# A change to a kernel

A Trainium2 kernel in Tile. Each change is traced through the code before it is run; then its result is given, and at the end why.

## The inputs

From the reference program:

~~~python
D_MODEL = 1024
BATCH = 1
SEQ = 1024
DEPTH = 1
CHUNK = 64
N_ATTN_HEADS = 8
HEAD_DIM = 64
ATTN_WIDTH = N_ATTN_HEADS * HEAD_DIM
CONV_GROUPS = 8
CONV_WIDTH_CH = 512
CONV_K = 3
Q_BLOCK = 128
FFN_HIDDEN = int(math.ceil(8 * D_MODEL / 3 / 256) * 256)
RMS_EPS = 1e-6
_COLS = [ATTN_WIDTH, ATTN_WIDTH, ATTN_WIDTH, N_ATTN_HEADS,
         CONV_WIDTH_CH, CONV_WIDTH_CH, CONV_WIDTH_CH,
         D_MODEL, D_MODEL]
IN_COLS = sum(_COLS)
_SPLITS = list(np.cumsum(_COLS)[:-1])
kernel_name = "hybrid_shortconv_fox_sandwich_block"
_drawn_inputs = setup_inputs
def setup_inputs(seed: int = 0) -> dict:
    key = jax.random.key(seed)
    ks = jax.random.split(key, 12)
    f32 = jnp.float32
    def nrm(k, shape, fan_in):
        return jax.random.normal(k, shape, f32) * (fan_in ** -0.5)
    def gain(k):
        return 1.0 + 0.05 * jax.random.normal(k, (DEPTH, D_MODEL), f32)
    return {
        "x": jax.random.normal(ks[0], (BATCH, SEQ, D_MODEL), f32),
        "norm_mix_pre": gain(ks[1]),
        "norm_mix_post": gain(ks[2]),
        "w_in": nrm(ks[3], (DEPTH, D_MODEL, IN_COLS), D_MODEL),
        "b_f": 2.0 + 0.5 * jax.random.normal(ks[4], (DEPTH, N_ATTN_HEADS), f32),
        "conv_w": nrm(ks[5], (DEPTH, CONV_K, CONV_WIDTH_CH), CONV_K),
        "w_branch": nrm(ks[6], (DEPTH, 2, ATTN_WIDTH, D_MODEL), ATTN_WIDTH),
        "w_out": nrm(ks[7], (DEPTH, D_MODEL, D_MODEL), D_MODEL),
        "norm_ffn_pre": gain(ks[8]),
        "norm_ffn_post": gain(ks[9]),
        "w_gate_up": nrm(ks[10], (DEPTH, D_MODEL, 2 * FFN_HIDDEN), D_MODEL),
        "w_down": nrm(ks[11], (DEPTH, FFN_HIDDEN, D_MODEL), FFN_HIDDEN),
    }
def setup_inputs(seed=0):
    import zlib
    import numpy as np
    out = dict(_drawn_inputs(seed))
    spreads = {}
    factors = {}
    for name, (base, spread) in spreads.items():
        noise = np.random.default_rng([zlib.crc32(name.encode()), seed]).standard_normal(out[name].shape)
        drawn = base * np.exp(spread * noise) if base else spread * noise
        out[name] = __import__('jax').numpy.asarray(drawn.astype(out[name].dtype))
    for name, factor in factors.items():
        out[name] = (out[name] * factor).astype(out[name].dtype)
    return out
~~~

## The kernel

This version passes the check below. Parts that the changes do not touch are left out, as marked.

~~~python
from collections import defaultdict, deque
from contextlib import ExitStack
from types import SimpleNamespace
import concourse.bass as bass
import concourse.tile as tile
from concourse import mybir
from concourse.masks import make_identity, make_upper_triangular
from concourse._compat import with_exitstack
F32 = mybir.dt.float32
F32R = mybir.dt.float32r
AF = mybir.ActivationFunctionType
ALU = mybir.AluOpType
PSUM = bass.MemoryType.PSUM
DRAM = bass.MemoryType.DRAM
P = 128
S = 1024
D = 1024
KT = D // P
ST = S // P
NC = 512
H = 8
HD = 64
AW = 512
FH = 2816
NF = FH // P
NK = NF // 2
NG = (NK + 1) // 2
EPS = 1e-6
BIG = 1e30
C_Q, C_K, C_V = 0, 512, 1024
C_GB, C_GC, C_HC = 1544, 2056, 2568
C_GATE_C, C_GATE_A = 3080, 4104
VF = AW + H
HV = VF // 2
TAIL = 4
NPRE = 11
# ... lines 37 to 54 left out
):
# ... lines 56 to 59 left out
        def __init__(self, name):
            self.name, self.engine = name, getattr(bass_nc, name)
        def __getattr__(self, name):
            def call(*args, **kw):
                ins = getattr(self.engine, name)(*args, **kw)
                if self.name in strict[0] and ins is not None:
                    tc.keep_in_program_order(ins)
                return ins
            return call
# ... lines 69 to 78 left out
    def pool(name, bufs=1, side="left", space=None):
        kw = dict(name=name, bufs=bufs)
        if space is not DRAM:
            kw["reuse_waits"] = "tile"
        if space is not None:
            kw["space"] = space
        else:
            kw["side"] = side
        stack = ExitStack()
        ctx.callback(stack.close)
        return stack.enter_context(tc.tile_pool(**kw)), stack.close
    def f32(ap):
        return ap.bitcast(F32)
    def add(o, a, b):
        nc.vector.tensor_tensor(o, a, b, op=ALU.add)
    def sub(o, a, b):
        nc.vector.tensor_tensor(o, a, b, op=ALU.subtract)
    def mul(o, a, b):
        nc.vector.tensor_tensor(o, a, b, op=ALU.mult)
    def pinned(call, *names):
        was, strict[0] = strict[0], names
        call()
        strict[0] = was
    def ahead(call, by=80):
        with tc.high_priority(offset=by):
            call()
    def copy(o, a):
        nc.scalar.activation(o, a, AF.Copy)
    def split(hi, lo, src):
        copy(hi, src)
        sub(lo, src, f32(hi))
    def mm3(ps, a, b, start, stop, **kw):
        ah, al = a
        bh, bl = b
        nc.tensor.matmul(ps, ah, bh, start=start, stop=False, **kw)
        nc.tensor.matmul(ps, ah, bl, start=False, stop=False, **kw)
        nc.tensor.matmul(ps, al, bh, start=False, stop=stop, **kw)
    cpool, _ = pool("const")
    stat, _ = pool("stat", 4, side="right")
    stat.tile([P, 56], F32, name="pad", bufs=1)
    dpool, _ = pool("dram", space=DRAM)
    c_dram = dpool.tile([H, S], F32, name="c_dram")
    v_dram = dpool.tile([S, AW], F32, name="v_dram")
    x2_dram = dpool.tile([S, D], F32, name="x2_dram")
    qk_dram = [dpool.tile([2, P, S], F32, name=f"qk_dram{j}") for j in range(4)]
    ya_dram = [dpool.tile([P, S], F32, name=f"ya_dram{m}") for m in range(4)]
    a_dram = {
        o: [dpool.tile([2, P, NC], F32, name=f"a_dram{o}{g}") for g in range(NG)]
        for o in ("A11", "A12", "A22", "S1", "S2", "S3", "S4")
    }
    pre_dram = [dpool.tile([2, P, NC], F32, name=f"pre_dram{f}") for f in range(NPRE)]
    ri_dram = [dpool.tile([2, S], F32, name=f"ri_dram{j}") for j in range(4)]
    wo_dram = dpool.tile([4, 4, P, 2, NC], F32, name="wo_dram")
    sg_dram = [dpool.tile([2, P, S], F32, name=f"sg_dram{d}") for d in range(8)]
    cw = cpool.tile([P, 4, 4], F32, name="cw")[:, :3, :]
    bf = cpool.tile([P, 2 * H], F32, name="bf")[:, :H]
    ff = cpool.tile([P, ST, H], F32, name="ff")
    ident = cpool.tile([P, P], F32, name="ident")
    make_identity(bass_nc, ident)
    tri = cpool.tile([P, P], F32, name="tri")
    make_upper_triangular(bass_nc, tri)
    ones = cpool.tile([P, P], F32, name="ones")
    nc.vector.memset(ones, 1.0)
    mask = cpool.tile([P, P], F32, name="mask")
    def bcast_row(row, p, **kw):
        g = p.tile([P, row.shape[-1]], F32, **kw)
        nc.sync.dma_start(g, row.partition_broadcast(P))
        return g
    def st_tile(name, w=1):
        return stat.tile([P, w], F32, tag=name, name=name)
    def rms_scale(ssq, rest=None, tile_=st_tile, w=1):
        return rms_finish(*rms_root(ssq, rest, tile_, w), tile_, w)
    def rms_root(ssq, rest=None, tile_=st_tile, w=1):
        va, sq = (tile_(n, w) for n in ("va", "sq"))
        eps = EPS if rest is None else rest
        nc.vector.tensor_scalar(va, ssq, 1.0 / D, eps, op0=ALU.mult, op1=ALU.add)
        if rest is None:
            nc.scalar.activation(sq, va, AF.Sqrt)
        else:
            nc.scalar.activation(sq, ssq, AF.Sqrt, scale=1.0 / D, bias=rest)
        return va, sq
    def rms_finish(va, sq, tile_=st_tile, w=1):
        r0 = tile_("r0", w)
        nc.vector.reciprocal(r0, sq)
        t0, r1 = (tile_(n, w) for n in ("t0", "r1"))
        if w == 1:
            nc.vector.scalar_tensor_tensor(t0, r0, va, r0, op0=ALU.mult, op1=ALU.mult)
        else:
            mul(t0, r0, va)
            mul(t0, t0, r0)
        nc.vector.tensor_scalar(t0, t0, -0.5, 1.5, op0=ALU.mult, op1=ALU.add)
        mul(r1, r0, t0)
        return r1
    zp, z_close = pool("z", side="right")
    def z_tile(name, dt=F32, w=S):
        return zp.tile([P, S], dt, tag="z", name=name, bufs=2)[:, :w]
    h_pool, h_close = pool("h1", side="right")
    def h_pair(name, shape):
        return [h_pool.tile(shape, F32R, name=f"{name}{t}") for t in "hl"]
# ... lines 178 to 184 left out
    ap.tile([P, 32], F32, name="pad")
# ... lines 186 to 188 left out
    def load_x(st):
        xt = ax.tile([P, D], F32, tag="x", name="xt", bufs=3)
        nc.sync.dma_start(xt, x2d[st * P : (st + 1) * P, :])
        return xt
    wrs = []
    def vf_tile(tag="vf", dt=F32):
        return ap.tile([P, VF + 8], dt, tag=tag, name=tag, bufs=6)[:, :VF]
    def wv_tile():
        k = len(wrs)
        wrs.append(
            ax.tile([P, VF], F32, tag="wr", name="wr", bufs=4) if k < 4 else vf_tile()
        )
    def load_wv(k):
        nc.sync.dma_start(wrs[k], win[k * P : (k + 1) * P, C_V : C_V + VF])
    strict[0] = engines
    ap.tile([P, D], F32, tag="hn", name="room", bufs=2)
# ... lines 205 to 207 left out
    gm = ax.tile([P, D], F32, name="gm")
# ... lines 209 to 221 left out
    wvh, wvl = (
        av.tile([P, KT, 2, HV + 12], F32R, name=n)[:, :, :, :HV] for n in ("wvh", "wvl")
    )
    spin = psa.tile([P, 4, P], F32, tag="mm", name="spin")
    for _ in range(33):
        nc.tensor.transpose(spin[:, 0, :], ident, ident)
    def split_wv(k, halves="hl"):
        wr = wrs[k].rearrange("p (n c) -> p n c", n=2)
        if "h" in halves:
            copy(wvh[:, k], wr)
        if "l" in halves:
            sub(wvl[:, k], wr, f32(wvh[:, k]))
    def norm_sum(st):
        xt = xq.popleft()
        hn = ap.tile([P, D], F32, tag="hn", name="hn", bufs=2)
        ssq = st_tile("ssq")
        nc.scalar.activation(hn, xt, AF.Square, accum_out=ssq)
        return xt, hn, ssq
    def norm_rest(st, xt, hn, rs):
        for c in (n1, n2) if st < 2 else (slice(0, D),):
            nc.vector.scalar_tensor_tensor(
                hn[:, c], xt[:, c], rs, gm[:, c], op0=ALU.mult, op1=ALU.mult
            )
        if st + 3 < ST:
            xq.append(load_x(st + 3))
        return hn
    def norm(st):
        xt, hn, ssq = norm_sum(st)
        return norm_rest(st, xt, hn, rms_scale(ssq))
    hraw = ah.tile([P, KT, NC], F32, name="hraw")
    def turned(hn, q):
        tp = psa.tile([P, 4, P], F32, tag="mm", name="tp")
        for k in range(4):
            kt = 4 * q + k
            nc.tensor.transpose(tp[:, k, :], hn[:, kt * P : (kt + 1) * P], ident)
        return tp
    def upper(st, tps):
        ss = slice(st * P, (st + 1) * P)
        ops = [tuple(t[:, :, ss] for t in b) for b in (hB11, hB21)]
        def rest():
            for q in range(2):
                copy(hraw[:, 4 * q : 4 * q + 4, ss], tps[q])
        return ops, rest
# ... lines 265 to 280 left out
        def rest():
            t12, t34 = (
                z_tile(n).rearrange("p (t k s) -> p t k s", t=2, k=4) for n in ("t12", "t34")
            )
            sub(t12[:, 0], b12, hraw[:, 0:4, ss])
            sub(t12[:, 1], tps[1], t12[:, 0])
            sub(t34[:, 0], tps[1], b12)
            sub(t34[:, 1], hraw[:, 4:8, ss], t12[:, 1])
            split(*(t[:, :, :, ss] for t in hT12), t12)
            split(*(t[:, :, :, ss] for t in hT34), t34)
        return [(b12h, b12l), bot], rest
    def w0_tiles():
        return [
            w0.tile([P, KT, P], dt, tag=n, name=n, bufs=1)
            for n, dt in (("r0", F32), ("h0", F32R), ("l0", F32R))
        ]
    PASSES = dict(hh=(0, wvh), lh=(1, wvh), hl=(0, wvl))
    def v_bank():
        return psa.tile([P, 2, NC], F32, tag="pv", name="pv", bufs=2)
    def v_mm(pv, ops, k, which, start=False, stop=False):
        half, w = PASSES[which]
        for n in range(2):
            nc.tensor.matmul(
                pv[:, n, :HV], ops[k // 4][half][:, k % 4, :], w[:, k, n, :],
                start=start, stop=stop,
            )
    def v_out(st, pv):
        vs = av.tile([P, VF + 8], F32, tag="vs", name="vs", bufs=2)[:, :VF]
        copy(vs.rearrange("p (n c) -> p n c", n=2), pv[:, :, :HV])
        nc.gpsimd.dma_start(v_dram[st * P : (st + 1) * P, :], vs[:, :AW])
        return lambda: add(ff[:, st, :], vs[:, AW:VF], bf)
# ... lines 312 to 326 left out
    def high(op, tp):
        copy(op[0], tp)
    def low(op, tp):
        sub(op[1], tp, f32(op[0]))
# ... lines 331 to 351 left out
    def v0(k, which, **kw):
        v_mm(pv0, op0, k, which, **kw)
# ... lines 354 to 383 left out
    def v1(k, which, **kw):
        v_mm(pv1, op1, k, which, **kw)
# ... lines 386 to 404 left out
    strict[0] = ("vector", "scalar")
    for st in range(2, ST):
        ops, rest = cur
        if st + 1 < ST:
            cur = turn(st + 1, hn)
        if st + 2 < ST:
            hn = norm(st + 2)
        if st == 2:
# ... lines 413 to 416 left out
        if st == 3:
# ... lines 418 to 420 left out
            )
        if st + 3 == ST:
            ax_close()
            w0, w0_close = pool("w0", side="right")
            r0, h0, l0 = w0_tiles()
            nc.sync.dma_start(r0, win[:, C_Q : C_Q + P].rearrange("(k p) m -> p k m", p=P))
            split(h0, l0, r0)
        if st + 1 == ST:
            strict[0] = ("vector", "scalar")
        v_tile(st, ops, rest if st + 1 == ST else None)
        if st + 1 < ST:
            rest()
        if st > 2:
# ... lines 434 to 439 left out
    def flat(t):
        return t.rearrange("p a b -> p (a b)")
    def kblk(t):
        return t.rearrange("p (a b) -> p a b", b=P)
    def wtile(tag, bufs, dt=F32, shape=(P, KT, P)):
        return wpool.tile(list(shape), dt, tag=tag, name=tag, bufs=bufs)
    def raw_t():
        return wtile("raw", 3)
    def hi_t():
        return wtile("hi", 4, F32R)
    def lo_t():
        return wtile("lo", 3, F32R)
    def s4_t():
        return wtile("s4", 1, F32, (P, 4, P))
    def s4h_t():
        return wtile("s4h", 2, F32R, (P, 4, P))
    def s4l_t():
        return wtile("s4l", 2, F32R, (P, 4, P))
    def kmaj(src):
        return src.rearrange("(k p) m -> p k m", p=P)
    LO, UP = slice(0, 4), slice(4, 8)
    def prep_first(src1, there=None):
        if there is None:
            r1 = raw_t()
            nc.sync.dma_start(r1, kmaj(src1))
            h1, l1 = hi_t(), lo_t()
            split(h1, l1, r1)
        else:
            r1, h1, l1 = there
        return dict(A11=(h1[:, LO], l1[:, LO]), A12=(h1[:, UP], l1[:, UP])), r1
# ... lines 470 to 492 left out
    def prep_pair(src1, src2):
        w, r1 = prep_first(src1)
        return {**w, **prep_rest(src2, r1)}
    def prep_rest_alone(src1, src2):
        r1 = raw_t()
        nc.sync.dma_start(r1, kmaj(src1))
        return prep_rest(src2, r1, True)
    def bank(psp, name):
        return psp.tile([P, NC], F32, tag="mm", name=name)
    def prod(ps, w, b, first):
        (ah, al), (bh, bl) = w, b
        kw = {} if first else dict(skip_group_check=True)
        for k in range(4):
            mm3(
                ps,
                (ah[:, k, :], al[:, k, :]),
                (bh[:, k, :], bl[:, k, :]),
                first and k == 0,
                k == 3,
                **kw,
            )
    def t_(tmp, name):
        return tmp.tile([P, NC], F32, tag=name, name=name)
    def strassen_firsts(ws, hb, psp, tmp):
        b1s = [bank(psp, "b1") for _ in ws]
        p1s = [t_(tmp, "c21") for _ in ws]
        for w, b1, p1 in zip(ws, b1s, p1s):
            prod(b1, w["A11"], hb[B11], True)
            copy(p1, b1)
        for w, b1 in zip(ws, b1s):
            prod(b1, w["A12"], hb[B21], False)
        return list(zip(b1s, p1s))
# ... lines 525 to 550 left out
    class Pairs:
        def __init__(self, srcs, prep=None):
            self.srcs = deque(srcs)
            self.q = deque()
            self.prep = prep or prep_pair
        def more(self):
            if self.srcs and len(self.q) < 2:
                self.q.append(self.prep(*self.srcs.popleft()))
        def get(self, more=True):
            while more and len(self.q) < 2 and self.srcs:
                self.more()
            return self.q.popleft()
    t0_, t0_close = pool("att0")
    pp, pp_close = pool("p", 2)
    pst, pst_close = pool("pst", space=PSUM)
    psm, psm_close = pool("psm", 6, space=PSUM)
    def wcols(c0):
        return win[:, c0 : c0 + P]
    jobs = [("qk", j, C_Q + j * P, C_K + j * P) for j in range(4)]
    for m in (0, 2):
        for i in (m, m + 1):
            jobs.append(("z", i, C_GC + i * P, C_HC + i * P))
        jobs.append(("gb", m, C_GB + m * P, C_GB + (m + 1) * P))
    jobs += [("gate", d, C_GATE_C + d * P, C_GATE_A + d * P) for d in range(8)]
    pairs = Pairs([(wcols(a), wcols(b)) for _, _, a, b in jobs[2:]])
    def forget_sums():
        tmp = s4_t().rearrange("p a b -> p (a b)").rearrange("p (n s h) -> n p s h", n=8, s=ST)
        names = ["na", "ea", "u1", "ln", "d1", "ru", "logf", "pre"]
        def ft(name):
            return tmp[names.index(name)]
        na = ft("na")
        nc.vector.scalar_tensor_tensor(na, ff, -1.0, ff, op0=ALU.mult, op1=ALU.min)
        ea = ft("ea")
        nc.scalar.activation(ea, na, AF.Exp)
        u1 = ft("u1")
        nc.vector.tensor_scalar(u1, ea, 1.0, None, op0=ALU.add)
        ln = ft("ln")
        nc.scalar.activation(ln, u1, AF.Ln)
        d1 = ft("d1")
        nc.vector.tensor_scalar(d1, u1, -1.0, None, op0=ALU.add)
        sub(d1, ea, d1)
        ru = ft("ru")
        nc.vector.reciprocal(ru, u1)
        mul(d1, d1, ru)
        add(ln, ln, d1)
        logf = ft("logf")
        nc.vector.scalar_tensor_tensor(logf, ff, 0.0, ln, op0=ALU.min, op1=ALU.subtract)
        pre = ft("pre")
        nc.gpsimd.memset(pre[:, 0, :], 0.0)
        for st in range(1, ST):
            add(pre[:, st, :], pre[:, st - 1, :], logf[:, st - 1, :])
        return logf, pre
    def forget_store(logf, pre):
        cps = bank(psm, "cps")[:, : ST * H].rearrange("p (s h) -> p s h", s=ST)
        nc.tensor.matmul(cps, tri, logf, start=True, stop=False)
        nc.tensor.matmul(cps, ones, pre, start=False, stop=True)
        cs_ = t0_.tile([P, H, ST], F32, name="cs_")
        copy(cs_, cps.rearrange("p s h -> p h s"))
        return cs_
    def forget_turn(cs_):
        ctp = bank(psm, "ctp")[:, :P]
        nc.tensor.transpose(ctp[: H * ST, :], cs_.rearrange("p h s -> p (h s)"), ident)
        cT = t0_.tile([H * ST, P], F32, name="cT")
        copy(cT, ctp[: H * ST, :])
        nc.gpsimd.dma_start(c_dram.rearrange("h (s p) -> (h s) p", p=P), cT)
    def cb_of(j, e, again=False):
        key = j, e, again
        if key not in cbs:
            p = t1 if j % 2 and not again else t0_
            cbs[key] = bcast_row(c_dram[2 * j + e], p, tag="cb", name="cb", bufs=2)
        return cbs[key]
    cbs, qks, stacks, vs_, rsums = {}, {}, {}, {}, {}
    def k_load(j):
        kl = flat(lo_t()) if j % 2 else z_tile("kl", F32R)
        nc.sync.dma_start(f32(kl), qk_dram[j][1])
        qks[j] = [None, kl]
    def q_load(j):
        qks[j][0] = flat(raw_t()) if j else z_tile("q0")
        nc.sync.dma_start(qks[j][0], qk_dram[j][0])
    def qk_tiles(j):
        stacks[j] = flat(hi_t()), flat(lo_t()), flat(hi_t()), qks[j][1]
    def split_q(j, c):
        qq, (qh, ql, _, _) = qks[j][0], stacks[j]
        nc.scalar.activation(qh[:, c], qq[:, c], AF.Copy, scale=-0.125)
        return lambda: nc.vector.scalar_tensor_tensor(
            ql[:, c], qq[:, c], -0.125, f32(qh[:, c]), op0=ALU.mult, op1=ALU.subtract
        )
    def split_k(j, c):
        _, _, kh, kl = stacks[j]
        copy(kh[:, c], f32(kl[:, c]))
        if c.stop == S:
            return lambda: sub(kl, f32(kl), f32(kh))
    def load_v(j):
        if j:
            t = t1.tile([P, ST, P], F32, tag="v", name="v", bufs=2)
        else:
            t = z_tile("v0").rearrange("p (s c) -> p s c", c=P)
        nc.sync.dma_start(
            t, v_dram[:, j * P : (j + 1) * P].rearrange("(s p) c -> p s c", p=P)
        )
        vs_[j] = t
    def qk(j, i):
        qh, ql, kh, kl = stacks[j]
        n = (i + 1) * P
        wide = n > NC
        sps = [pss.tile([P, 2, NC], F32, tag="S", name="sp", bufs=2) for _ in range(1 + wide)]
        parts = [(0, n // 2), (n // 2, n)] if wide else [(0, n)]
        qi = slice(i * P, (i + 1) * P)
        for b, (k0, k1) in enumerate(parts):
            for x, (q_, k_) in enumerate(((qh, kh), (qh, kl), (ql, kh))):
                for e in range(2):
                    r = slice(e * HD, (e + 1) * HD)
                    out_ = sps[e][:, b] if wide else sps[0][:, e]
                    nc.tensor.matmul(
                        out_[:, : k1 - k0], q_[r, qi], k_[r, k0:k1],
# ... lines 666 to 668 left out
    def groups(t):
        rows_ = steps[t][1]
        if len(rows_) == 1:
            return [[(rows_[0], 0)], [(rows_[0], 1)]]
        return [[(i, 0), (i, 1)] for i in rows_]
    def row_of(j, i, e):
        return cb_of(j, e, j == 3 and i > 3)
    def mask_of(t, i):
        j = steps[t][0]
        for e in range(2):
            c = row_of(j, i, e)[:, i * P : (i + 1) * P]
            nc.gpsimd.tensor_tensor(c, c, mask, op=ALU.add)
    def p_tile(t, e):
        if (t, e) not in ps_:
            if t == 1:
                ps_[t, e] = flat(wtile("sx", 1) if e else raw_t())
            else:
                ps_[t, e] = (t1 if t % 2 else t0_).tile([P, S], F32, tag="p", name="pt", bufs=2)
        return ps_[t, e]
    def p_cols(t, i, e):
        o = sum(x + 1 for x in steps[t][1] if x > i) * P
        return p_tile(t, e)[:, o : o + (i + 1) * P]
    def row_max(t, i, e):
        j = steps[t][0]
        n = (i + 1) * P
        sp, b = sps[t, i][e]
        cb = row_of(j, i, e)
        pt, nm = p_cols(t, i, e), st_tile("nm")
        if n <= NC:
            args = pt, sp[:, b, :n], cb[:, :n]
        else:
            args = (
                pt.rearrange("p (b k) -> p b k", b=2),
                sp[:, :, : n // 2],
                cb[:, :n].rearrange("p (b k) -> p b k", b=2),
            )
        nc.vector.tensor_tensor_reduce(
            *args, 1.0, 3e38, op0=ALU.add, op1=ALU.min, accum_out=nm
        )
        nms[t, i, e] = nm
    def expo(t, i, e):
        c = e * ST + i
        pt = p_cols(t, i, e)
        nc.scalar.activation(
            pt, pt, AF.Exp, bias=nms.pop((t, i, e)), scale=-1.0,
            accum_out=rsums[steps[t][0]][:, c : c + 1],
        )
    def turn_bank(t, e, half, engine):
        n = sum(i + 1 for i in steps[t][1])
        ks = range(4 * half, min(4 * half + 4, n))
        if not ks:
            return
        if (t, e) not in ptTs:
            ptTs[t, e] = (
                t1.tile([P, ST, P], F32, tag="pT", name="ptT", bufs=4)
                if t
                else raw_t()
            )
        tps = pss.tile([P, 4, P], F32, tag="T", name="tps", bufs=2)
        for k in ks:
            nc.tensor.transpose(
                tps[:, k - ks[0], :], ps_[t, e][:, k * P : (k + 1) * P], ident
            )
        o, a = ptTs[t, e][:, ks[0] : ks[-1] + 1, :], tps[:, : len(ks), :]
        def drain():
            if engine == "ACT":
                copy(o, a)
            else:
                nc.vector.tensor_copy(o, a)
        return drain
    steps = [(j, r) for j in range(3) for r in ((7,), (6,), (5,), (4,), (3, 2), (1, 0))]
    steps += [(3, r) for r in ((3, 2), (1, 0), (7,), (6,), (5,), (4,))]
    NU = len(steps)
    sps, nms, ps_, ptTs = {}, {}, {}, {}
    def step_qk(t):
        j, rows_ = steps[t]
        if j not in rsums:
            rsums[j] = t0_.tile([P, 4 * ST], F32, tag="rsum", name="rsum", bufs=2)[:, : 2 * ST]
        for i in rows_:
            sps[t, i] = qk(j, i)
    def last_pair(w):
        ma, mb = (pst.tile([P, NC], F32, tag=t, name=t) for t in ("ma", "mb"))
        def pr(ps, a, b, first):
            prod(ps, w[a], h1b[b], first)
        c21, c12, c22, c11 = (t_(pp, n) for n in ("c21", "c12", "c22", "so"))
        all_ = slice(0, S)
        mask_of(0, 7)
        nc.scalar.activation(warm, ones[:, 0:1], AF.Exp)
        pr(ma, "A11", B11, True)
        copy(c21, ma)
        pr(mb, "A12", B21, True)
        qk_tiles(0)
        lows = split_q(0, all_), split_k(0, all_)
        add(c11, c21, mb)
        for low in lows:
            low()
        load_v(0)
        pr(ma, "S2", T2, True)
        add(c12, c21, ma)
        pr(mb, "S1", T1, True)
        add(c22, c21, mb)
        step_qk(0)
        row_max(0, 7, 0)
        expo(0, 7, 0)
        row_max(0, 7, 1)
        expo(0, 7, 1)
        mask_of(1, 6)
# ... lines 776 to 794 left out
    def wo_load(n):
        k, c = divmod(n, 4)
        r, h, l = w0_tiles()
        for slot, (row, half) in enumerate(((k, 1), (k, 0), (4 + k, 0), (4 + k, 1))):
            c0 = half * NC + c * P
            pinned(
# ... lines 801 to 805 left out
        def cut():
            for o, a, b in ((4, 0, 1), (5, 3, 4), (6, 3, 0), (7, 2, 5)):
                sub(r[:, o], r[:, a], r[:, b])
            split(h[:, 4:], l[:, 4:], r[:, 4:])
        def store():
            for hl, t in enumerate((h, l)):
                nc.scalar.dma_start(
                    wo_dram[:, k, :, hl, c * P : (c + 1) * P].rearrange("o p m -> p o m"),
                    f32(t[:, 4:]),
                )
        return cut, store
    side = {}
    def do(f, *args):
        return lambda: f(*args)
# ... lines 820 to 823 left out
    for ij, (kind, j, _, _) in enumerate(jobs):
# ... lines 825 to 834 left out
        if ij < 2:
            if ij == 0:
                r1 = raw_t()
                nc.sync.dma_start(r1, kmaj(wcols(jobs[1][2])))
                t0_.tile([P, S], F32, tag="p", name="room", bufs=2)
                h1, l1 = (
                    kblk(t0_.tile([P, S], F32R, tag="cb", name=n, bufs=2)) for n in ("h1", "l1")
# ... lines 842 to 867 left out
        if kind == "qk":
            so = pp.tile([P, NC], F32, tag="so", name="so")
# ... lines 870 to 877 left out
        elif kind == "gb":
            for m, parts in ((j, (c11, c12)), (j + 1, (c21, c22))):
                zt = zts.pop(m)
                for n in range(2):
                    o = n * NC
                    ot = pp.tile([P, NC], F32, tag="so", name="ot")
# ... lines 884 to 897 left out
        else:
            so = c11
            strict[0] = ()
            if ij < len(jobs) - 1:
                so = pp.tile([P, NC], F32, tag="so", name="so")
# ... lines 903 to 915 left out
    um = um_pool.tile([P, KT, S], F32, name="um")
    yb_pool, yb_close = pool("yb", side="right")
    yb = yb_pool.tile([P, 4, S], F32, name="yb")
    tp_, tp_close = pool("att3")
    def halves_of(n):
        return [
            tp_.tile([P, 4, NC], F32R, tag=f"y{t}{n}", name=f"y{t}{n}", bufs=1) for t in "hl"
        ]
    ya2 = [halves_of(n) for n in range(2)]
    def sg_tile():
        return tp_.tile([P, NC], F32, tag="sg", name="sg", bufs=4)
    t1, t1_close = pool("att1")
    strict[0] = engines
    yas = {}
    def load_ya(n, m):
        yr = (wtile("sx", 1) if (n, m) == (1, 0) else raw_t()).rearrange(
            "p (m a) b -> p m (a b)", m=2
        )
        for x in range(2):
            nc.sync.dma_start(yr[:, x], ya_dram[m + x][:, (n1, n2)[n]])
            yas[n, m + x] = yr[:, x]
    def halve(hi, lo, src):
        copy(hi, src)
        return lambda: sub(lo, src, f32(hi))
    def split_ya(n, m):
        yh, yl = ya2[n]
        return halve(yh[:, m, :], yl[:, m, :], yas.pop((n, m)))
    was, sgs = {}, {}
    def load_wa(d):
        was[d] = s4_t()
        nc.sync.dma_start(
            was[d], w_branch[0, 0][:, d * P : (d + 1) * P].rearrange("(k p) m -> p k m", p=P)
        )
    def load_sg(d):
        for n, ns in enumerate((n1, n2)):
            sgs[d, n] = sg_tile()
            nc.sync.dma_start(sgs[d, n], sg_dram[d][0][:, ns])
    def split_wa(d):
        wh, wl = s4h_t(), s4l_t()
        r, was[d] = was[d], (wh, wl)
        return halve(wh, wl, r)
    def branch_a(d, n, psp, tag):
        ns = (n1, n2)[n]
        ps = psp.tile([P, NC], F32, tag=tag, name="pba")
        wh, wl = was[d]
        for k in range(4):
            mm3(
                ps, (wh[:, k, :], wl[:, k, :]), (ya2[n][0][:, k, :], ya2[n][1][:, k, :]),
                k == 0, k == 3,
            )
            yield None if k < 3 else lambda: mul(um[:, d, ns], sgs[d, n], ps)
    FILL = [(d, n) for n in range(2) for d in range(2)]
    FILL += [(d, n) for d in range(2, 6) for n in range(2)] + [(6, 0)]
    def filler():
        for d, n in FILL:
            yield from branch_a(d, n, pst, "mb")
    invs, rbs = {}, {}
    def inverse(j):
        invs[j] = st_tile("ri", 2 * ST)
        nc.vector.reciprocal(invs[j], rsums[j])
    def inverse_rows(j, psp, tag, bufs=1):
        tr = psp.tile([P, 4, P], F32, tag=tag, name="tr", bufs=bufs)[: 2 * ST, 0, :]
        nc.tensor.transpose(tr, invs[j], ident)
        def drain():
            rT = t1.tile([2 * ST, P], F32, tag="rT", name="rT", bufs=2)
            nc.vector.tensor_copy(rT, tr)
            for e in range(2):
                nc.sync.dma_start(
                    ri_dram[j][e].rearrange("(i p) -> i p", p=P), rT[e * ST : (e + 1) * ST, :]
                )
            rb = rbs[j] = tp_.tile([P, S], F32, tag="rb", name="rb", bufs=1)
            for e in range(2):
                nc.sync.dma_start(
                    rb[e * HD : (e + 1) * HD, :], ri_dram[j][e].partition_broadcast(HD)
                )
        return drain
    po = [None]
    def pv_pair(t):
        j, rows_ = steps[t]
        k0 = 0
        for i in rows_:
            if i % 4 == 3:
                po[0] = pst.tile([P, 4, P], F32, tag="ma", name="po")
            for k in range(i + 1):
                for e in range(2):
                    nc.tensor.matmul(
                        po[0][e * HD : (e + 1) * HD, i % 4, :],
                        vs_[j][:, k, e * HD : (e + 1) * HD],
                        ptTs[t, e][:, k0 + k, :],
                        start=(k == 0),
                        stop=(k == i),
                    )
            k0 += i + 1
            if i % 4 == 0:
                copy(
                    yb[:, j, i * P : (i + 4) * P].rearrange("p (a b) -> p a b", a=4),
                    po[0],
                )
    def divide(j, n):
        ns = (n1, n2)[n]
        mul(yb[:, j, ns], yb[:, j, ns], rbs[j][:, ns])
    fill = filler()
    units = {7: 2, 8: 2, 9: 4, 10: 4, 11: 4}
    units |= {12: 3, 13: 1, 14: 2, 15: 2, 16: 4, 17: 4}
    units |= {18: 2, 19: 2, 20: 3, 21: 1, 22: 2, 23: 2, 24: 4, 25: 4}
    wbr = {}
    wbh, wbl = [], []
    def load_kv(j):
        cb_of(j, 0)
        cb_of(j, 1)
        k_load(j)
        load_v(j)
    def load_wb(k):
        wbr[k] = flat(wtile("sx", 1) if k == 3 else raw_t())
        nc.sync.dma_start(wbr[k], w_branch[0, 1][k * P : (k + 1) * P, :])
    def split_wb(k):
        wbh.append(flat(hi_t()))
        wbl.append(z_tile("wbl", F32R) if k == 1 else flat(lo_t()))
        return halve(wbh[k], wbl[k], wbr[k])
    cuts, at = defaultdict(list), defaultdict(list)
    for j, k1_, k2_, q1_, q2_ in ((1, 2, 3, 4, 5), (2, 10, 10, 10, 11), (3, 14, 15, 16, 17)):
        cuts[k1_] += [do(qk_tiles, j), do(split_k, j, n1)]
        cuts[k2_].append(do(split_k, j, n2))
        cuts[q1_].append(do(split_q, j, n1 if j == 3 else n2))
        cuts[q2_].append(do(split_q, j, n2 if j == 3 else n1))
    for t, n, m in (
        (6, 0, 0), (6, 0, 1), (7, 0, 2), (7, 0, 3), (8, 1, 0), (9, 1, 1), (9, 1, 2), (9, 1, 3),
    ):
        cuts[t].append(do(split_ya, n, m))
    for d, t in enumerate((6, 8, 11, 13, 17, 20, 23, 25)):
        cuts[t].append(do(split_wa, d))
    for k, t in enumerate((20, 22, 24, 25)):
        cuts[t].append(do(split_wb, k))
    at[2].append(do(q_load, 1))
    for t, j in ((7, 2), (13, 3)):
        at[t] += [do(load_kv, j), do(q_load, j)]
    for t, n, m in ((2, 0, 0), (3, 0, 2), (3, 1, 0), (6, 1, 2)):
        at[t].append(do(load_ya, n, m))
    for d, t in enumerate((2, 6, 8, 11, 13, 17, 20, 23)):
        at[t].append(do(load_wa, d))
    for d, t in enumerate((3, 6, 10, 11, 15, 17, 21, 24)):
        at[t].append(do(load_sg, d))
    at[18] += [do(cb_of, 3, 0, True), do(cb_of, 3, 1, True)]
    for k in range(4):
        at[19].append(do(load_wb, k))
    rows = {9: 0, 14: 1, 20: 2}
    for t, j in rows.items():
        at[t - 1].append(do(inverse, j))
        for n in range(2):
            at[t + 2 + n].append(do(divide, j, n))
    load_kv(1)
    for t in range(2, NU + 2):
        turned = None
        now = groups(t) if t < NU else ([], [])
        back = t - 1 if t <= NU else None
        wide = back and sum(i + 1 for i in steps[back][1]) > 6
        if t < NU:
            step_qk(t)
        if t > 6:
            pv_pair(t - 2)
        if t in rows:
            turned = inverse_rows(rows[t], pst, "mb")
        if t == NU + 1:
            turned = inverse_rows(3, pss, "T", 2)
        if back:
            da = turn_bank(back, 0, 0, "ACT")
            db = turn_bank(back, 0, 1, "DVE")
            da()
        if t <= 6:
            pv_pair(t - 2)
        for i, e in now[0]:
            row_max(t, i, e)
        if t < NU and len(steps[t][1]) > 1:
            mask_of(t, steps[t][1][1])
        if turned:
            turned()
        if back and db:
            db()
        for i, e in now[0]:
            expo(t, i, e)
        if t == NU:
            inverse(3)
        lows = [f for f in (g() for g in cuts.pop(t, ())) if f]
        muls = [m for m in (next(fill, None) for _ in range(units.get(t, 0))) if m]
        if back:
            dc = turn_bank(back, 1, 0, "ACT" if wide else "DVE")
            dd = turn_bank(back, 1, 1, "DVE" if wide else "ACT")
        for i, e in now[1]:
            row_max(t, i, e)
        if back:
            dc()
            if dd:
                dd()
        for i, e in now[1]:
            expo(t, i, e)
        if t + 1 < NU:
            mask_of(t + 1, steps[t + 1][1][0])
        for f in lows + muls + at.pop(t, []):
            f()
    assert not at and not cuts and next(fill, None) is None, (at, cuts)
    pss_close()
    pst_close()
    psm, psm_close = pool("psm2", 8, space=PSUM)
    t1_close()
    def yb_split(n, ks):
        ns = (n1, n2)[n]
        for k in ks:
            split(yb2[n][0][:, k, :], yb2[n][1][:, k, :], yb[:, k, ns])
    for m in branch_a(KT - 1, 0, psm, "mm"):
        pass
    for n in range(2):
        nc.scalar.activation(sgs[KT - 1, n], sgs[KT - 1, n], AF.Sigmoid)
    m()
    yb2 = [halves_of(0)]
    for m in branch_a(KT - 2, 1, psm, "mm"):
        pass
    yb_split(0, (0, 1))
    m()
    for m in branch_a(KT - 1, 1, psm, "mm"):
        pass
    divide(3, 0)
    yb_split(0, (2, 3))
# ... lines 1138 to 1144 left out
    def x_tile(n, p=None):
        return (p or wx).tile([P, 2, 4, NC], F32R, tag=f"x{n}", name=f"x{n}", bufs=1)
    def both(t):
        return t[:, 0], t[:, 1]
    wo = [None] * 7
    def load_wo(o, k):
        nc.sync.dma_start(f32(wo[o][:, :, k, :]), wo_dram[o - T1, k])
    def cut_wo(w, ops):
        for h, (o, row, cols) in enumerate(ops):
            wr = w[:, (n1, n2)[h]]
            nc.sync.dma_start(wr, wout_d[row * P : (row + 1) * P, cols])
            split(*(wo[o][:, hl, row % 4, :] for hl in range(2)), wr)
    for n, o in enumerate((B11, B21, T2, T1)):
        wo[o] = x_tile(n)
    loads = [(o, k) for o in (T2, T1) for k in range(4)]
    PAIRS = ST // 2
    firsts, s3 = [None] * PAIRS, [None] * PAIRS
    def blocks(i):
        a, b = (slice(t * P, (t + 1) * P) for t in (2 * i, 2 * i + 1))
        return um[:, LO, a], um[:, UP, a], um[:, LO, b], um[:, UP, b]
    def first_ops(i, th, tl):
        a = slice(2 * i * P, (2 * i + 1) * P)
        if i:
            split(th, tl, um[:, :, a])
            firsts[i] = dict(A11=(th[:, LO], tl[:, LO]), A12=(th[:, UP], tl[:, UP]))
        else:
            firsts[i] = {}
            for o, src, h, l in zip(("A11", "A12"), blocks(i), th, tl):
                split(h, l, src)
                firsts[i][o] = h, l
    def minus(i, o, a, b, op=ALU.subtract):
        e = nc.vector if i else nc.gpsimd
        e.tensor_tensor(o, a, b, op=op)
    def sums(i, t):
        a11, a12, a21, a22 = blocks(i)
        s3[i] = t
        minus(i, t, a11, a21)
        minus(i, a21, a21, a22, ALU.add)
        minus(i, a11, a21, a11)
        minus(i, a12, a12, a11)
    for n in range(2):
        ns = slice(n * NC, (n + 1) * NC)
        for d in range(KT):
# ... lines 1188 to 1196 left out
            ps = psm.tile([P, NC], F32, tag="mm", name="pbb")
# ... lines 1198 to 1224 left out
    def st2(name, bufs=2):
        return ep.tile([P, 2], F32, tag=name, name=name, bufs=bufs)
    def scale2(ssq):
        return rms_scale(ssq, None, lambda n, w: st2(n), 2)
    def square(src, acc):
        junk = ep.tile([P, NC], F32, tag="junk", name="junk")
        nc.scalar.activation(junk, src, AF.Square, accum_out=acc)
    sx = wtile("sx", 1)
    for i in range(1, PAIRS):
        first_ops(i, hi_t(), lo_t())
        sums(i, ep.tile([P, 4, P], F32, name="s3") if i == 3 else sx[:, 4 * i - 4 : 4 * i])
    def load_xt(st):
        xt = ep.tile([P, D], F32, name="xt") if st % 3 == 2 else z_tile("xt")
        nc.gpsimd.dma_start(xt, x2d[st * P : (st + 1) * P, :])
        return xt
# ... lines 1240 to 1244 left out
    def first(i):
        b1s[i] = pk.tile([P, NC], F32, tag="p1", name="p1")
        prod(b1s[i], firsts[i]["A11"], wob[B11], True)
        t = raw_t() if i < 3 else ep.tile([P, KT, P], F32, name="keep")
        keeps.append(flat(t))
        copy(keeps[i][:, n2], b1s[i])
    def second(i):
        q = bank(psm, "q")
        prod(q, firsts[i]["A12"], wob[B21], True)
        add(keeps[i][:, n1], keeps[i][:, n2], q)
        square(keeps[i][:, n1], qas[i][:, 0:1])
# ... lines 1256 to 1270 left out
    def p_s2(i):
        prod(b1s[i], rests[i]["S2"], wob[T2], False)
        copy(keeps[i][:, n2], b1s[i])
    def p_s1(i):
        b3s[i] = bank(psm, "b3")
        prod(b3s[i], rests[i]["S1"], wob[T1], True)
    def p_s3(i):
        prod(b1s[i], rests[i]["S3"], wob[T3], False)
        c22s[i] = t_(fe, "c22")
        def keep():
            copy(c22s[i], b1s[i])
            add(c22s[i], c22s[i], b3s[i])
        ahead(keep)
        square(c22s[i], qbs[i][:, 1:2])
    def p_s4(i):
        prod(b3s[i], rests[i]["S4"], wob[B22], False)
        add(keeps[i][:, n2], keeps[i][:, n2], b3s[i])
        square(keeps[i][:, n2], qbs[i][:, 0:1])
    def p_a22(i):
        prod(b1s[i], rests[i]["A22"], wob[T4], False)
        square(b1s[i], qas[i][:, 1:2])
    def e_norm(i):
# ... lines 1293 to 1295 left out
        tt = keeps[i], ep.tile([P, D], F32, tag="t", name="tt", bufs=1)
        xp = [xts.popleft() for _ in range(2)]
        ssq = st2("ssq")
        for e, parts in enumerate(
            (((slice(0, D), keeps[i]),), ((n1, b1s[i]), (n2, c22s[i])))
        ):
# ... lines 1302 to 1310 left out
        for e in range(2):
            nc.vector.scalar_tensor_tensor(
                tt[e], xp[e], rs[:, e : e + 1], gpr, op0=ALU.mult, op1=ALU.mult
            )
            if 2 * i + 3 + e < ST:
                xts.append(load_xt(2 * i + 3 + e))
        turned.append(tt)
    def e_turn(i):
        for e in range(2):
            st = 2 * i + e
            ss = slice(st * P, (st + 1) * P)
            for q in range(2):
                tp = psm.tile([P, 4, P], F32, tag="mm", name="tp")
                def turns():
                    for k in range(4):
                        kt = 4 * q + k
                        nc.tensor.transpose(
                            tp[:, k, :], turned[i][e][:, kt * P : (kt + 1) * P], ident
                        )
# ... lines 1330 to 1338 left out
    for k in (0, 2):
        w = ep.tile([P, D], F32, tag="t", name="wr", bufs=1)
        cut_wo(w, ((B22, 4 + k, n2), (B22, 5 + k, n2)))
    def f_src(f):
        return wgu[:, f * P : (f + 1) * P], wgu[:, FH + f * P : FH + (f + 1) * P]
    FIRSTS = [*range(2, NPRE), 0, 1]
    begun, kept = {}, {}
    def f_begin(n, b1, p1):
        f = FIRSTS[n]
        w, _ = prep_first(f_src(f)[0])
        prod(b1, w["A11"], hb[B11], True)
        copy(p1, b1)
        if f > 1:
            nc.gpsimd.dma_start(pre_dram[f][0], p1)
        begun[n] = w, b1, p1
    def f_end(n, c11):
        f = FIRSTS[n]
        w, b1, p1 = begun.pop(n)
        prod(b1, w["A12"], hb[B21], False)
        copy(c11, b1)
        if f > 1:
            nc.gpsimd.dma_start(pre_dram[f][1], c11)
        else:
            kept[f] = p1, c11
    h2b11 = x_tile(1)
    hb = [both(h2b11)]
    def half_split(b, i):
        ss = slice(2 * i * P, (2 * i + 2) * P)
        split(hb[b][0][:, :, ss], hb[b][1][:, :, ss], um[:, (LO, UP)[b], ss])
    def h2_sums(sl):
        a = slice(sl * P, (sl + 1) * P)
        b = slice(NC + sl * P, NC + (sl + 1) * P)
        b11, b12 = um[:, 0:4, a], um[:, 0:4, b]
        b21, b22 = um[:, 4:8, a], um[:, 4:8, b]
        u, w = wtile("sx", 1), kblk(z_tile("w"))
        sub(u[:, LO], b12, b11)
        sub(u[:, UP], b22, u[:, LO])
        sub(w[:, LO], b22, b12)
        sub(w[:, UP], b21, u[:, UP])
        for o, t in ((T2, u[:, UP]), (T1, u[:, LO]), (T3, w[:, LO]), (T4, w[:, UP])):
            split(hb[o][0][:, :, a], hb[o][1][:, :, a], t)
# ... lines 1380 to 1404 left out
    def begin_early(f):
        if f == 2:
            raw_t()
        f_begin(f, pk.tile([P, NC], F32, tag="p1", name="b1"), early[f])
    def end_early(f):
        f_end(f, flat(s4_t()))
# ... lines 1411 to 1427 left out
    hch = hc_pool.tile([P, 4, NC], F32R, name="hch")
    hcl = hc_pool.tile([P, 4, NC], F32R, name="hcl")
    hb[B22] = hch, hcl
    def first_tile(n, name, slot):
        f = FIRSTS[n]
        return um[:, slot, (n1, n2)[f]] if f < 2 else t_(fp, name)
# ... lines 1434 to 1446 left out
    def pairs_of(t):
        return flat(t).rearrange("p (a b) -> p a b", a=2)
    def y_slot(f):
        return um[:, 4 * (f // 2 % 2) + f % 2, :]
    def y_sums(k):
        y1, y2 = y_slot(2 * k), y_slot(2 * k + 1)
        u = um[:, 4 * (k % 2) + 2 : 4 * (k % 2) + 4, :].rearrange("p a (b c) -> p (a b) c", b=2)
        ops = dict(A11=y1[:, n1], A12=y2[:, n1], A22=y2[:, n2])
        ops |= {f"S{n + 1}": u[:, n] for n in range(4)}
        add(ops["S1"], y1[:, n2], ops["A22"])
        sub(ops["S3"], ops["A11"], y1[:, n2])
        sub(ops["S2"], ops["S1"], ops["A11"])
        sub(ops["S4"], ops["A12"], ops["S2"])
        for o, t in ops.items():
            nc.gpsimd.dma_start(a_dram[o][k // 2][k % 2], t)
# ... lines 1462 to 1500 left out
    gfo = gp.tile([P, D], F32, name="gfo")
    tl = [gp.tile([P, 2, NC], F32, name=f"tl{g}") for g in range(NG)]
    gp.tile([P, D], F32, tag="x2", name="room", bufs=4)
    gp.tile([P, 2, NC], F32, tag="graw", name="room", bufs=4)
    tk = [gp.tile([P, 2, NC], F32, name=f"tk{g}") for g in range(NG)]
    count = {"raw": 0, "ops": 1}
    SETS = TAIL
    def cut(t, g):
        return t[:, : min(2, NK - 2 * g)]
    def g_tile(tag, bufs, dt=F32):
        return gp.tile([P, 2, NC], dt, tag=tag, name=tag, bufs=bufs)
    def d_raw():
        count["raw"] += 1
        n = count["raw"]
        return pairs_of(raw_t()) if n < 3 or n % 2 else g_tile("graw", 4)
    def d_ops():
        n = count["ops"] % SETS
        count["ops"] += 1
        hi = [
            pairs_of(hi_t()) if 2 * n + x < 4 else g_tile("ghi", 2 * SETS - 4, F32R)
            for x in range(2)
        ]
        lo = [
            pairs_of(lo_t()) if 2 * n + x < 3 else g_tile("glo", 2 * SETS - 3, F32R)
            for x in range(2)
        ]
        return (hi[0], lo[0]), (hi[1], lo[1])
    def load_w(h, cols, g, t=None):
        t = cut(d_raw() if t is None else t, g)
        nc.sync.dma_start(t, wd[h][:, 2 * g : min(2 * g + 2, NK), cols])
        return t
# ... lines 1532 to 1538 left out
            def then():
                if g == 0:
                    load_w(0, n1, g, k)
                sub(k, load_w(0, n2, g), k)
            return w, then
        if o == "T1":
            def then():
                load_w(1, n2, g, l)
                sub(k, l, k)
            return k, then
        if o == "B22":
            def then():
                load_w(0, n1, g, l)
                sub(l, k, l)
# ... lines 1553 to 1575 left out
    def get_down():
        while jobs_d and len(ready) < 3:
            ready.append(prep_down(*jobs_d.popleft()))
        return ready.popleft()
    def banks():
        return [bank(psm, "pd") for _ in range(4)]
    def down(acc, ops, k, sl, start, stop, first):
        (ah, al), (bh, bl) = ops
        ss = slice(sl * P, (sl + 1) * P)
        kw = {} if first else dict(skip_group_check=True)
        mm3(
            acc[sl], (ah[:, k, ss], al[:, k, ss]), (bh[:, k, :], bl[:, k, :]),
            start, stop, **kw,
        )
# ... lines 1590 to 1607 left out
    def quarter(slot):
        return [um[:, slot + sl // 2, (sl % 2) * NC : (sl % 2 + 1) * NC] for sl in range(4)]
    p1, c22, c11, c12 = (quarter(s_) for s_ in (4, 6, 0, 2))
    def wide(name, w=4):
        return gp.tile([P, w], F32, name=name)
    sums = {n: wide(f"sum_{n}") for n in ("c11", "c12", "c22", "c21", "both", "rest")}
    wide("pad", 80)
    def sq_scale(o, c, key, sl):
        junk = gp.tile([P, NC], F32, tag="junk", name="junk", bufs=2)
        nc.scalar.activation(junk, c, AF.Square, accum_out=sums[key][:, sl : sl + 1])
        mul(o, c, gfo[:, n1 if key in ("c11", "c21") else n2])
    def load_x2(tile_):
        xt = gp.tile([P, D], F32, tag="x2", name="x2t", bufs=4)
        nc.sync.dma_start(xt, x2_dram[tile_ * P : (tile_ + 1) * P, :])
        return xt
    def finish(tile_, xt, rs, parts):
        for ns, c in parts:
            nc.vector.scalar_tensor_tensor(c, c, rs, xt[:, ns], op0=ALU.mult, op1=ALU.add)
            nc.sync.dma_start(o2d[tile_ * P : (tile_ + 1) * P, ns], c)
    rs0, xts0 = [], []
    def rows_0(sl):
        if sl == 0:
            for t in range(4):
                xts0.append(load_x2(t))
                sq_scale(c12[t], c12[t], "c12", t)
            add(sums["both"], sums["c11"], sums["c12"])
            rs0.append(rms_scale(sums["both"], None, wide, 4))
        finish(sl, xts0[sl], rs0[0][:, sl : sl + 1], ((n1, c11[sl]), (n2, c12[sl])))
    xts1 = []
    def rows_1(sl):
        xts1.append(load_x2(4 + sl))
        sq_scale(c22[sl], c22[sl], "c22", sl)
        if sl == 3:
            nc.vector.tensor_scalar(
                sums["rest"], sums["c22"], 1.0 / D, EPS, op0=ALU.mult, op1=ALU.add
            )
    def last(sl):
        sq_scale(p1[sl], xb[sl], "c21", sl)
        one = slice(sl, sl + 1)
        rs = rms_scale(sums["c21"][:, one], sums["rest"][:, one])
        finish(4 + sl, xts1[sl], rs, ((n2, c22[sl]), (n1, p1[sl])))
    def to(dst, how, *src):
        return lambda sl: how(dst[sl], *(t[sl] for t in src))
# ... lines 1651 to 1669 left out
_INS = [
# ... lines 1671 to 1673 left out
_OUTS = [((1, S, D), "float32")]
def kernel(**inputs):
# ... lines 1676 to 1684 left out
    for name in _INS:
        a = _np.ascontiguousarray(inputs[name])
        arrays[f"in_{name}_dram"] = a
        args.append(
            nc.dram_tensor(
# ... lines 1690 to 1692 left out
    for i, (shape, dtype) in enumerate(_OUTS):
        dt = _mybir.dt.from_np(_np.dtype(dtype))
        args.append(nc.dram_tensor(f"out_{i}_dram", shape, dt, kind="ExternalOutput").ap())
# ... lines 1696 to 1700 left out
~~~

## The check

Each version is built for the chip and then run in the instruction-level simulator with its race detector on. The run must end, and the outputs must be finite and agree with the reference within bounds. A version can fail by a data race, a semaphore race, a deadlock, NaN or inf, wrong values, a read of memory that it has not written, or a refusal by the build. The simulator fills memory that was never written with NaN and refuses most reads of bytes that still belong to an earlier tile. Tile gives a tile its slot at its first write; tiles of one tag take their slots in the order in which the code first writes them, while other ready work may be reordered; a deadlock over slots is found when the kernel is built.

## Change 1, to the kernel above

~~~diff
--- before.py
+++ after.py
@@ -610,7 +610,7 @@
     def forget_turn(cs_):
         ctp = bank(psm, "ctp")[:, :P]
         nc.tensor.transpose(ctp[: H * ST, :], cs_.rearrange("p h s -> p (h s)"), ident)
-        cT = t0_.tile([H * ST, P], F32, name="cT")
+        cT = t0_.tile([H * ST, P], F32, tag="cT", name="cT")
         copy(cT, ctp[: H * ST, :])
         nc.gpsimd.dma_start(c_dram.rearrange("h (s p) -> (h s) p", p=P), cT)
     def cb_of(j, e, again=False):
@@ -720,7 +720,7 @@
             return
         if (t, e) not in ptTs:
             ptTs[t, e] = (
-                t1.tile([P, ST, P], F32, tag="pT", name="ptT", bufs=4)
+                t1.tile([P, ST, P], F32, tag="pT", name="ptT", bufs=6)
                 if t
                 else raw_t()
             )
@@ -977,7 +977,7 @@
         tr = psp.tile([P, 4, P], F32, tag=tag, name="tr", bufs=bufs)[: 2 * ST, 0, :]
         nc.tensor.transpose(tr, invs[j], ident)
         def drain():
-            rT = t1.tile([2 * ST, P], F32, tag="rT", name="rT", bufs=2)
+            rT = t0_.tile([H * ST, P], F32, tag="cT", name="rT")[: 2 * ST]
             nc.vector.tensor_copy(rT, tr)
             for e in range(2):
                 nc.sync.dma_start(
@@ -1015,9 +1015,13 @@
         ns = (n1, n2)[n]
         mul(yb[:, j, ns], yb[:, j, ns], rbs[j][:, ns])
     fill = filler()
-    units = {7: 2, 8: 2, 9: 4, 10: 4, 11: 4}
-    units |= {12: 3, 13: 1, 14: 2, 15: 2, 16: 4, 17: 4}
-    units |= {18: 2, 19: 2, 20: 3, 21: 1, 22: 2, 23: 2, 24: 4, 25: 4}
+    units = {7: 2, 8: 2, 9: 1, 10: 3, 11: 4, 12: 4}
+    units |= {13: 1, 14: 3, 15: 1, 16: 3, 17: 4, 18: 4}
+    units |= {19: 1, 20: 3, 21: 1, 22: 3, 23: 4, 24: 4, 25: 4}
+    def due(t):
+        if t < 8:
+            return [t - 2]
+        return [t - 3, t - 2] if t % 2 else []
     wbr = {}
     wbh, wbl = [], []
     def load_kv(j):
@@ -1042,7 +1046,7 @@
         (6, 0, 0), (6, 0, 1), (7, 0, 2), (7, 0, 3), (8, 1, 0), (9, 1, 1), (9, 1, 2), (9, 1, 3),
     ):
         cuts[t].append(do(split_ya, n, m))
-    for d, t in enumerate((6, 8, 11, 13, 17, 20, 23, 25)):
+    for d, t in enumerate((6, 8, 12, 14, 17, 20, 23, 25)):
         cuts[t].append(do(split_wa, d))
     for k, t in enumerate((20, 22, 24, 25)):
         cuts[t].append(do(split_wb, k))
@@ -1051,14 +1055,14 @@
         at[t] += [do(load_kv, j), do(q_load, j)]
     for t, n, m in ((2, 0, 0), (3, 0, 2), (3, 1, 0), (6, 1, 2)):
         at[t].append(do(load_ya, n, m))
-    for d, t in enumerate((2, 6, 8, 11, 13, 17, 20, 23)):
+    for d, t in enumerate((2, 6, 8, 12, 14, 17, 20, 23)):
         at[t].append(do(load_wa, d))
-    for d, t in enumerate((3, 6, 10, 11, 15, 17, 21, 24)):
+    for d, t in enumerate((3, 6, 11, 12, 16, 18, 22, 24)):
         at[t].append(do(load_sg, d))
     at[18] += [do(cb_of, 3, 0, True), do(cb_of, 3, 1, True)]
     for k in range(4):
         at[19].append(do(load_wb, k))
-    rows = {9: 0, 14: 1, 20: 2}
+    rows = {9: 0, 15: 1, 21: 2}
     for t, j in rows.items():
         at[t - 1].append(do(inverse, j))
         for n in range(2):
@@ -1072,7 +1076,8 @@
         if t < NU:
             step_qk(t)
         if t > 6:
-            pv_pair(t - 2)
+            for u in due(t):
+                pv_pair(u)
         if t in rows:
             turned = inverse_rows(rows[t], pst, "mb")
         if t == NU + 1:
@@ -1082,7 +1087,8 @@
             db = turn_bank(back, 0, 1, "DVE")
             da()
         if t <= 6:
-            pv_pair(t - 2)
+            for u in due(t):
+                pv_pair(u)
         for i, e in now[0]:
             row_max(t, i, e)
         if t < NU and len(steps[t][1]) > 1:
~~~

### Trace

1. The diff, hunk by hunk.
- `forget_turn`: `cT` gets the explicit tag "cT" in `t0_`.
- `turn_bank`: tag "pT" in `t1` goes from 4 to 6 slots of 4096 B.
- `inverse_rows`: `rT` moves from `t1` (2 slots) to the `t0_` tag "cT", shape [64, 128] sliced to 16 rows.
- `units` is redistributed, and `due(t)` is new.
- `split_wa` moves d=2, 3 to t=12, 14.
- `load_wa` moves d=3, 4 to 12, 14. `load_sg` becomes 3, 6, 11, 12, 16, 18, 22, 24. `rows` becomes {9, 15, 21}.
- Both `pv_pair(t - 2)` calls become loops over `due(t)`.

2. `cT` and `rT`. `pool("att0")` has bufs 1, so tag "cT" has one slot of 512 B. Writers in code order are `cT`, then `rT` for j=0, 1, 2 (t=9, 15, 21) and j=3 (t=25). Could one slot lock up? Each `rT` is read only by two `nc.sync.dma_start` calls to `ri_dram[j]` in the same `drain`, and `cT` only by the gpsimd DMA to `c_dram`. None of those readers comes after the next writer, so the slot frees. `t0_` still serves `p_tile` in this loop. `nc.vector.tensor_copy(rT, tr)` writes partitions 0..15, and the DMAs read rows 0..7 and 8..15. Rows 16..63 are never read.

3. Does `due` cover every step once? NU = 18 + 6 = 24, and t runs 2..25. t=2..7 gives 0..5; t=8 gives nothing; 9 gives 6, 7; 11 gives 8, 9; 13 gives 10, 11; 15 gives 12, 13; 23 gives 20, 21; 25 gives 22, 23. All 24 appear, in order. Every u is at most t-2, and `turn_bank(back, ...)` for u drained in iteration u+1, so `ptTs[u, e]` is written first.

4. The shared `po[0]`, one "ma" bank. It is taken at i%4 == 3 and copied out at i%4 == 0. j=1: steps 6..9 are rows 7, 6, 5, 4, at t=9 and 11; steps 10, 11 are (3,2), (1,0), at t=13. j=3 runs (3,2), (1,0) at t=21, then 7, 6 at 23 and 5, 4 at 25. The sequence on the bank is unchanged, and each new `po` follows the previous copy. The start flag of a later column clears written-bits over the bank, but earlier columns are finished by then; the Trainium skill's PSUM page says bits, not data, are cleared. The two heads lie in different quadrants.

5. "pT" slots. Step s takes two slots, so step s reuses those of step s-3. Turn 8 (t=9) reuses step 5, read at t=7. Turn 9 (t=10) reuses step 6, read at t=9. Turn 10 (t=11) reuses step 7, read at t=9. Turn 23 (t=24) reuses step 20, read at 23. Turn 4 (t=5), in the early part where the turn precedes the product, reuses step 1, read at t=3. No writer waits for a later reader.

6. V tiles, two slots of tag "v". v3 takes v1's slot through `load_kv` in at[13]. Step 11 is read at the start of t=13, and at[13] runs at the end. Closed by that order. v2 loads in at[7] into the other slot.

7. The filler count. The three lines sum to 16 + 16 + 20 = 52, and `FILL` has 4 + 8 + 1 = 13 groups of 4 yields, 52. The final assert holds.

8. "mb" has one slot, shared by `pba` and `tr`. Would `tr` land inside an open group, so that the PE's program order waits on itself? Running totals: after t=8, 4; after 14, 20; after 20, 36. `tr` appears at 9, 15, 21, each on a multiple of four, with the group's `mul` emitted at the end of the previous iteration. Totals after 9..14 are 5, 8, 12, 16, 17, 20, and after 15..20 they are 21, 24, 28, 32, 33, 36. No iteration finishes a group and begins another, so no `pba` precedes the previous `mul`.

9. Weights. The low half of `split_wa` is emitted at the iteration's end, after the filler matmuls, so the split must come in an earlier iteration than first use. First uses of d=0..6 are t=7, 9, 13, 17, 19, 23, 25; splits are 6, 8, 12, 14, 17, 20, 23. d=2 is closest, 12 before 13, and holds. Slot reuse (two slots): d2 after d0's last read at t=11; d3 (14) after d1's at 12; d4 (17) after d2's at 16; d5 (20) after d3's at 18; d6 (23) after d4's at 22; d7 (25) after d5's at 24. `load_wa(d+1)` sits in the iteration of split d, and `lows` precede the `at` entries, so the single "s4" slot is read out first.

10. `sg`, four slots. d2 loads in at[11]: it replaces the n=0 tiles of d0 and d1, whose `mul`s are in t=8 and 10, emitted before. d3 at 12 replaces their n=1 tiles (`mul`s in 11, 12); d4 at 16 replaces d2 (`mul`s in 14, 16); d5 at 18 replaces d3 (17, 18); d6 at 22 replaces d4 (20, 22); d7 at 24 replaces d5 (23, 24). Every load precedes its use: d2 at 11 before 14, d6 at 22 before 25.

11. Normalisation. `inverse(j)` runs in at[8], at[14], at[20]. `rsums[1]`'s slot is next written by j=3 at t=18, after 14. `rb` has one slot: divides fall at 11, 12; 17, 18; 23, 24, before the refills at 15, 21, 25. The yb rows are copied by 13 for j=1 and 19 for j=2, before divides 17 and 23. All `at` keys are at most 24.

12. `ya2`: n=0 is split at t=6, 7, and g0 uses k=0, 1 at t=7 and k=2, 3 at t=8. n=1 is split by 9 and first used at 11.

13. Space, in bytes. `wpool` 55296, z 8192, um 32768, yb 16384, att3 45056, t0_ 17408, const 2432 printed. t1: v 8192, p 8192, cb 8192, pT 24576, total 49152. Sum 226688. Tag rows of `stat` add 592 to about 2304 depending on padding, giving at most 228992 against 224 KiB = 229376. The earlier version is 7168 lower, about 220000, already above the 208 KiB that the Trainium skill's SBUF page calls usable after descriptor scratch; so this kernel is not held to that figure. The exact limit and any unseen small tiles are not printed. Without moving `rT` the total would be 1024 higher, and the move buys that back. The space fits on these lines, narrowly.

14. Weighing. Ordering, slots, counts and first reads all close. The riskiest new access is `rT` in the single "cT" slot, closed by its readers all lying in the same `drain`; the tightest schedule is `tr` on "mb", closed by totals 4, 20, 36. The remaining exposure is a build refusal over space, possible but not shown. The forecast is a pass.

Verdict before the run: it passes the check (chance of passing: 80 in 100).

### Result

The version passed the check. It also gave the right result on a Trainium2 chip.

## Why change 1 passed

A near version deadlocked:

~~~text
DeadlockException: Deadlock detected!
Tile pba_4247 (needed by I-4248, InstMatmult from kernel.py::64) is waiting for a slot of tag 'mb' of pool 'pst' (bufs=1); all of that tag's slots are held by pba_4171.
If the tiles on a line above must be live at the same time, raise bufs= for their tag or give some of them another tag.
  line 1702, in kernel: with _tile.TileContext(nc) as tc:
~~~

From that version to this one:

~~~diff
--- before.py
+++ after.py
@@ -1016,7 +1016,7 @@
         mul(yb[:, j, ns], yb[:, j, ns], rbs[j][:, ns])
     fill = filler()
-    units = {7: 2, 8: 4, 9: 2, 10: 5, 11: 3}
-    units |= {12: 4, 13: 1, 14: 3, 15: 1, 16: 5, 17: 2}
-    units |= {18: 3, 19: 1, 20: 3, 21: 1, 22: 3, 23: 1, 24: 4, 25: 4}
+    units = {7: 2, 8: 2, 9: 1, 10: 3, 11: 4, 12: 4}
+    units |= {13: 1, 14: 3, 15: 1, 16: 3, 17: 4, 18: 4}
+    units |= {19: 1, 20: 3, 21: 1, 22: 3, 23: 4, 24: 4, 25: 4}
     def due(t):
         if t < 8:
@@ -1047,5 +1047,5 @@
     ):
         cuts[t].append(do(split_ya, n, m))
-    for d, t in enumerate((6, 7, 11, 13, 17, 20, 23, 25)):
+    for d, t in enumerate((6, 8, 12, 14, 17, 20, 23, 25)):
         cuts[t].append(do(split_wa, d))
     for k, t in enumerate((20, 22, 24, 25)):
@@ -1056,12 +1056,12 @@
     for t, n, m in ((2, 0, 0), (3, 0, 2), (3, 1, 0), (6, 1, 2)):
         at[t].append(do(load_ya, n, m))
-    for d, t in enumerate((2, 6, 8, 11, 13, 17, 20, 23)):
+    for d, t in enumerate((2, 6, 8, 12, 14, 17, 20, 23)):
         at[t].append(do(load_wa, d))
-    for d, t in enumerate((3, 6, 10, 11, 15, 17, 21, 24)):
+    for d, t in enumerate((3, 6, 11, 12, 16, 18, 22, 24)):
         at[t].append(do(load_sg, d))
     at[18] += [do(cb_of, 3, 0, True), do(cb_of, 3, 1, True)]
     for k in range(4):
         at[19].append(do(load_wb, k))
-    rows = {9: 0, 14: 1, 20: 2}
+    rows = {9: 0, 15: 1, 21: 2}
     for t, j in rows.items():
         at[t - 1].append(do(inverse, j))
~~~

The easiest place to break is the single "mb" slot of `pst`. A `pba` tile frees it only when `mul(um[:, d, ns], sgs[d, n], ps)` has run, and that `mul` is emitted at `for f in lows + muls + at.pop(t, [])`, after every filler matmul of the iteration. So one iteration must not finish a four-unit group and begin the next. That rule comes from the code.

The passing `units` give running totals 2, 4, 5, 8, 12, 16, 17, 20, 21, 24, 28, 32, 33, 36, 37, 40, 44, 48, 52. No step goes past a multiple of four. `tr`, which shares "mb", appears after totals 4, 20 and 36.

The near version's `units` begin `7: 2, 8: 4`. Iteration 8 goes from 2 to 6 and starts a second `pba` while the first waits for its `mul`. Its totals 8 to 13 (t=10) and 25 to 30 (t=16) do the same.

The message says that a `pba` needed by an `InstMatmult` waits for "mb", held by another `pba`; the iteration is likely t=8. The probable cycle: the matmul blocks the later transposes on the PE, `dd`'s VectorE copy waits for those (at t=8 `back` is 7, so `wide` holds and `dc` goes to ACT), and the `mul` stands behind it. The build stopped, so nothing reached a chip.

The trace in hindsight. The forecast was right. Step 8 decided it: it asks about the "mb" slot, gives the totals and states that "No iteration finishes a group and begins another". The message shows what that excludes. It prints totals to t=20 only; the rest, 37, 40, 44, 48, 52, agree.

One remark is false: step 9 calls d=2 the closest split, but d=0 (6 before 7) and d=1 (8 before 9) are just as close; its conclusion stands. Recounted: `due` covers 0 to 23, `FILL` gives 13 groups and 52 units, and the printed tiles sum to 226688 bytes.

Step 13 rested on a guess about padding and the limit; the result settles that the space suffices. Step 8 takes program order on the PE from `strict[0] = engines`, whose list is left out.

To carry over. When filler matmul work is redistributed over iterations, its PSUM tag has one slot and the engines are kept in program order, sum the units per iteration and check that no iteration passes a group boundary while the read that frees the slot is emitted later in the same iteration.
